# A change to a kernel

A Trainium2 kernel in Tile for eight cores. Each change is traced through the code before it is run; then its result is given, and at the end why.

## The inputs

From the reference program:

~~~python
D_MODEL = 1024
BATCH = 1
SEQ = 1024
DEPTH = 1
HEAD_DIM = 64
D_MIX = D_MODEL
DIFF_HEADS = (3 * D_MIX) // (8 * HEAD_DIM)
DIFF_DV = HEAD_DIM
DIFF_DK = HEAD_DIM // 2
DSA_HEADS = (3 * D_MIX) // (8 * HEAD_DIM)
DSA_DH = HEAD_DIM
DSA_LATENT = 2 * HEAD_DIM
N_IDX_HEADS = 8
D_IDX = 64
DSA_TOPK_MAX = 256
RET_HEADS = D_MIX // HEAD_DIM - DIFF_HEADS - DSA_HEADS
RET_DK = HEAD_DIM
RET_DV = HEAD_DIM
RET_CHUNK = 128
Q_BLOCK = 128
ROPE_BASE = 10000.0
NORM_EPS = 1e-6
NEG = -1e30
IDX_SCALE = (N_IDX_HEADS ** -0.5) * (D_IDX ** -0.5)
IN_SIZES = (
    DIFF_HEADS * 2 * DIFF_DK,
    DIFF_HEADS * 2 * DIFF_DK,
    DIFF_HEADS * DIFF_DV,
    DSA_HEADS * DSA_DH,
    DSA_LATENT,
    N_IDX_HEADS * D_IDX,
    D_IDX,
    N_IDX_HEADS,
    RET_HEADS * RET_DK,
    RET_HEADS * RET_DK,
    RET_HEADS * RET_DV,
    D_MIX,
)
IN_COLS = sum(IN_SIZES)
kernel_name = "hymba_style_diff_dsa_retention_trunk"
_drawn_inputs = setup_float32
def setup_float32(seed: int = 0) -> dict:
    key = jax.random.key(0)
    ks = jax.random.split(key, 11)
    f32 = jnp.float32
    x = jax.random.normal(ks[0], (BATCH, SEQ, D_MODEL), f32)
    attn_norm = 1.0 + 0.02 * jax.random.normal(ks[1], (DEPTH, D_MODEL), f32)
    w_in = jax.random.normal(ks[2], (DEPTH, D_MODEL, IN_COLS), f32) * D_MODEL ** -0.5
    diff_lambda = 0.1 * jax.random.normal(ks[3], (DEPTH, 4, DIFF_DK), f32)
    diff_norm = 1.0 + 0.02 * jax.random.normal(ks[4], (DEPTH, DIFF_DV), f32)
    kv_norm = 1.0 + 0.02 * jax.random.normal(ks[5], (DEPTH, DSA_LATENT), f32)
    w_uk = jax.random.normal(ks[6], (DEPTH, DSA_HEADS, DSA_DH, DSA_LATENT), f32) * DSA_LATENT ** -0.5
    w_uv = jax.random.normal(ks[7], (DEPTH, DSA_HEADS, DSA_LATENT, DSA_DH), f32) * DSA_LATENT ** -0.5
    ret_norm = 1.0 + 0.02 * jax.random.normal(ks[8], (DEPTH, RET_DV), f32)
    w_out = jax.random.normal(ks[9], (DEPTH, D_MIX, D_MODEL), f32) * (D_MIX ** -0.5) * (2 * DEPTH) ** -0.5
    final_norm = 1.0 + 0.02 * jax.random.normal(ks[10], (D_MODEL,), f32)
    return {"x": x, "attn_norm": attn_norm, "w_in": w_in, "diff_lambda": diff_lambda,
            "diff_norm": diff_norm, "kv_norm": kv_norm, "w_uk": w_uk, "w_uv": w_uv,
            "ret_norm": ret_norm, "w_out": w_out, "final_norm": final_norm}
def setup_float32(seed=0):
    import zlib
    import numpy as np
    out = dict(_drawn_inputs(seed))
    spreads = {}
    factors = {'attn_norm': 4.254,
     'diff_lambda': 3.831,
     'diff_norm': 8.0,
     'kv_norm': 8.0,
     'ret_norm': 8.0,
     'final_norm': 2.922}
    for name, (base, spread) in spreads.items():
        noise = np.random.default_rng([zlib.crc32(name.encode()), seed]).standard_normal(out[name].shape)
        drawn = base * np.exp(spread * noise) if base else spread * noise
        out[name] = __import__('jax').numpy.asarray(drawn.astype(out[name].dtype))
    for name, factor in factors.items():
        out[name] = (out[name] * factor).astype(out[name].dtype)
    return out
def setup_inputs():
    return {k: jnp.asarray(v).astype(jnp.bfloat16) for k, v in setup_float32(0).items()}
~~~

## The kernel

This version passes the check below. Parts that the changes do not touch are left out, as marked.

~~~python
import math
import ml_dtypes
import numpy as np
import concourse.bass as bass
from concourse import mybir
BF = mybir.dt.bfloat16
F32 = mybir.dt.float32
FH = mybir.dt.float16
A = mybir.AluOpType
AF = mybir.ActivationFunctionType
AX = mybir.AxisListType
NB = 16
C_DQ, C_DK, C_DV, C_SQ, C_CKV, C_IQ, C_IK, C_IW = 0, 384, 768, 1152, 1536, 1664, 2176, 2240
C_RQ, C_RK, C_RV, C_G, C_END = 2248, 2504, 2760, 3016, 4040
EPS = 1e-6
NEG = -1e30
def input_shard_spec():
    return {}
def tables():
    S = 1024
# ... lines 21 to 30 left out
    for c in range(8):
        tok = key[c]
        ks = key.reshape(-1)
# ... lines 34 to 43 left out
def kernel(tc, ins, outs):
    nc = tc.nc
    V, S, P, T = nc.vector, nc.scalar, nc.gpsimd, nc.tensor
    ALL = [list(range(8))]
# ... lines 48 to 53 left out
    with contextlib.ExitStack() as es:
        sb = es.enter_context(tc.sbuf_pool(name="sb", bufs=1))
        wk = es.enter_context(tc.sbuf_pool(name="wk", bufs=2))
        ps = es.enter_context(tc.psum_pool(name="ps", bufs=2))
        ET = mybir.EngineType
        def t_(shape, dt=F32, name=None, tag=None):
            return sb.tile(shape, dt, name=name, tag=tag or name)
        def mm(shape=(128, 512), dt=F32, name="mm"):
            return ps.tile(list(shape), dt, name=name, tag="mm", bufs=2)
        def acc(shape=(128, 512), dt=F32, name="acc"):
            return ps.tile(list(shape), dt, name=name, tag="acc", bufs=2)
        def s2():
            return ps.tile([128, 2, 512], F32, name="s2", tag="s2", bufs=2)
        ld = nc.sync.dma_start
        xv = ins["x"][0].rearrange("(j r i) d -> r j i d", j=8, r=8, i=NB)
        wv = ins["w_in"][0].rearrange("(k p) c -> p k c", p=128)
# ... lines 70 to 72 left out
        def wload(w, c0, c1, k0, k1):
            ld(out=w[:, k0:k1, :], in_=wv[:, k0:k1, c0:c1])
        def after(w, dep):
            V.tensor_copy(w, dep)
        es.enter_context(tc.manual_schedule(engines={ET.PE, ET.Activation, ET.DVE, ET.Pool, ET.SP}))
        ik_all = t_([128, 8, 2, 128], BF, "ik_all")
        c1 = tc.collective(replica_groups=ALL, shared_outs=[ik_all[:]], sems=1)
        cc1 = c1.__enter__()
        wA = wtile("wA", C_CKV, C_RQ)
        wload(wA, C_CKV, C_RQ, 0, 2)
        idf = t_([128, 128], F32, "idf")
        ld(out=idf[:], in_=ident_d[:])
        gcol8 = t_([8, 128], BF, "gcol8")
        ld(out=gcol8[:], in_=ins["attn_norm"][0].rearrange("(k p) -> k p", p=128))
        pid = nc.sync.partition_id()
        x_sb = t_([128, 1024], BF, "x_sb")
        ld(out=x_sb[:], in_=xv[bass.ds(pid, 1)].rearrange("r j i d -> (r j) i d"))
        wload(wA, C_CKV, C_RQ, 2, 5)
        wload(wA, C_CKV, C_RQ, 5, 8)
        fc = t_([128, 1536], F32, "fc")
        ld(out=fc[:, 0:1024], in_=ftab_d[bass.ds(pid, 1), :, 0:1024].rearrange("r p c -> (r p) c"))
        wB = wtile("wB", C_DK, C_SQ)
        wload(wB, C_DK, C_SQ, 0, 4)
        wload(wB, C_DK, C_SQ, 4, 8)
        small = t_([128, 1024 + 64 + 128 + 64 + 128], BF, "small")
        def bload(off, ap, n):
            ld(out=small[:, off:off + n], in_=ap.partition_broadcast(128))
# ... lines 100 to 104 left out
        ld(out=iot[:], in_=iot_d[:])
        bc = t_([128, 128 + NB], BF, "bc")
        ld(out=bc[:], in_=btab_d[bass.ds(pid, 1)].rearrange("r p c -> (r p) c"))
        wC = wtile("wC", C_RQ, C_G)
        wD = wtile("wD", C_DQ, C_DK)
        wE = wtile("wE", C_SQ, C_CKV)
        wG = wtile("wG", C_G, C_END)
        wO = t_([128, 8, 1024], BF, "wO")
        wuk = t_([128, 3, 128], BF, "wuk")
        wuv = t_([128, 6, 64], BF, "wuv")
        onesb = t_([128, 128], BF, "onesb")
        V.memset(onesb[:], 1.0)
        warm = t_([128, 512], BF, "warm")
        V.memset(warm[:], 0.0)
        S.activation(warm[0:1, 0:1], onesb[0:1, 0:1], AF.Exp)
# ... lines 120 to 127 stand in the diff
        mW = t_([128, 256], FH, "mW")
        iks = t_([128, 4, 64], BF, "iks")
        rqB = t_([128, 2, 2, 128], BF, "rqB")
        qD = t_([128, 4, 3, 128], FH, "qD")
        nmd = t_([128, 4, 96], BF, "nmd")
        V.memset(mT[96:128, 0:4, :], 1.0)
        V.memset(mV[:, 0:390], 1.0)
        V.memset(iks[:, 3, :], 0.0)
        V.memset(qD[:], 0.0)
        V.memset(rqB[:], 0.0)
        V.memset(nmd[:], 0.0)
        onesf = t_([128, 128], F32, "onesf")
        P.memset(onesf[:], 1.0)
        mhalf = t_([128, 16], F32, "mhalf")
        P.memset(mhalf[:], -0.5)
        epsc = t_([128, 1], F32, "epsc")
        P.memset(epsc[:], EPS)
# ... lines 145 to 148 left out
        pTs = [t_([128, 12, 128], FH, f"pT{k}") for k in range(4)]
        P.memset(pTs[3][:, :, 0:NB * 7], 0.0)
        P.memset(pTs[2][:, :, 0:NB * 6], 0.0)
        idb = t_([128, 128], BF, "idb")
        V.tensor_copy(idb[:], idf[:])
        idh = t_([128, 128], FH, "idh")
        V.tensor_copy(idh[:], idf[:])
        def rstd(out, ssq, scale, n):
            P.tensor_scalar(out, ssq, scale, EPS, A.mult, A.add)
            P.tensor_tensor(out, out, mhalf[:, :n], A.pow)
# ... lines 159 to 165 left out
        for _ in range(9):
            T.matmul(wp[:], onesb[:], warm[:], start=True, stop=True)
        junk = t_([128, 1024], BF, "junk")
# ... lines 169 to 174 left out
        id6 = t_([128, 6, 128], BF, "id6")
        P.tensor_copy(id6[:], idb[:].unsqueeze(1).to_broadcast([128, 6, 128]))
        xg = t_([128, 8, 128], F32, "xg")
        xh = t_([128, 8, 128], BF, "xh")
        xl = t_([128, 8, 128], BF, "xl")
        uT = t_([128, 8, 128], FH, "uT")
# ... lines 181 to 204 left out
        V.tensor_copy(iks[:, 0:2, :], ikf[:].unsqueeze(1).to_broadcast([128, 2, 64]))
        V.tensor_tensor(iks[:, 2, :], ikf[:], iks[:, 0, :], A.subtract)
        V.tensor_tensor(uT[:], xg[:], rb[:, :128].unsqueeze(1).to_broadcast([128, 8, 128]), A.mult)
        ikt = acc((128, 2, 128), BF, "ikt")
        for a in range(2):
            T.transpose(ikt[:, a, :], iks[:, 2 * a:2 * a + 2, :].rearrange("p a b -> p (a b)"), idb[:])
        iproj(iq_p, C_IQ, C_IK, 1, range(2, 8))
        ik_mine = t_([128, 2, 128], BF, "ik_mine")
        S.copy(ik_mine[:], ikt[:])
        n1 = cc1.remote_dma_broadcast_einops(ik_all[:].rearrange("p r a t -> p r (a t)"), ik_mine[:].rearrange("p a t -> p (a t)"),
                                             remote_sem=cc1.sems[0], repeat="R p f -> S p R f")
        cc1.wait_inc(cc1.sems[0], n1, acquire=[ik_all[:]])
        c1.__exit__(None, None, None)
        aT = t_([128, 8, 4, 128], FH, "aT", "wA")
        aV = t_([128, 8, 518], FH, "aV")
        c2 = tc.collective(replica_groups=ALL, shared_outs=[aT[:], aV[:]], sems=2)
        P.memset(pTs[1][:, :, 0:NB * 5], 0.0)
        P.memset(pTs[0][:, :, 0:NB * 4], 0.0)
        aw = t_([128, 8], F32, "aw")
        V.tensor_single_scalar(aw[:], ikw[:], -1.0, A.mult)
# ... lines 225 to 238 stand in the diff
        iqT = t_([128, 8, 128], BF, "iqT")
        csq = t_([128, 1], F32, "csq")
        S.activation(junk[:, 0:128], ck_p[:, 0:128], AF.Square, accum_out=csq[:])
# ... lines 242 to 319 stand in the diff
            k, c = (kA, c) if c < 4 else (kR, c - 5)
            return k[0:p1, c, j].rearrange("p r i -> p (r i)")
        rng = t_([128, 1], F32, "rng")
        V.tensor_tensor(rng[:], mx[:], lo[:], A.subtract)
        stp = t_([128, NR], F32, "stp")
        V.tensor_scalar(stp[:], c3[:], rng[:], None, A.mult)
        nst = t_([128, NR], F32, "nst")
        V.tensor_single_scalar(nst[:], stp[:], -1.0, A.mult)
        cnt = t_([128, 1], F32, "cnt")
        an = t_([128, 1], F32, "an")
        n2 = t_([128, 1], F32, "n2")
        mm_ = t_([128, 1], F32, "mm_")
        base = t_([128, 2], F32, "base")
        t1 = t_([128, 1], F32, "t1")
        V.scalar_tensor_tensor(n2[:], stp[:, 0:1], -2.0, lo[:], A.mult, A.subtract)
        V.tensor_tensor(t1[:], lo[:], stp[:, 0:1], A.add)
        def probes(r):
            S.activation(jf[:], score[:], AF.Sign, bias=n2[:], accum_out=an[:])
            V.tensor_scalar(jb[:], score[:], t1[:], None, A.is_ge, A.add, accum_out=cnt[:])
            V.scalar_tensor_tensor(base[:, 0:1], stp[:, r:r + 1], -2.0 / 3 if r < NR - 1 else -1.25, t1[:], A.mult, A.add)
            V.scalar_tensor_tensor(base[:, 1:2], stp[:, r:r + 1], 1.0 / 3 if r < NR - 1 else 1.25, t1[:], A.mult, A.subtract)
        def narrow(r):
            V.tensor_single_scalar(an[:], an[:], -512.0, A.is_ge)
            V.scalar_tensor_tensor(mm_[:], cnt[:], 256.0, an[:], A.is_ge, A.add)
            V.scalar_tensor_tensor(n2[:], mm_[:], nst[:, r:r + 1], base[:, 1:2], A.mult, A.add)
            V.scalar_tensor_tensor(t1[:], mm_[:], stp[:, r:r + 1], base[:, 0:1], A.mult, A.add)
        acd = t_([128, 12, 128], BF, "acd")
        def diff_scores(j, pr, p1):
            n = 128 - NB * j
            sp = s2()
            for b in range(2):
                c = 2 * pr + b
                T.matmul(sp[:, b, 0:3 * n], kT(c, j, p1), qD[0:p1, c, :, NB * j:128], start=True, stop=False)
                T.matmul(sp[:, b, 0:3 * n].rearrange("p (a t) -> p a t", a=3)[:, :, 0:NB], bc[:, 0:128],
                         id6[:, 0:3, NB * j:NB * j + NB], start=False, stop=True)
            return sp[:, :, 0:3 * n].rearrange("p b (a t) -> p b a t", a=3)
        def diff_max(j, pr):
            sv = diff_scores(j, pr, 96)
            dst = acd[:, 6 * pr:6 * pr + 6, NB * j:128].rearrange("p (b a) t -> p b a t", b=2)
# ... lines 359 to 365 stand in the diff
            if do[pr] is None:
                do[pr] = acc()
            sv = diff_scores(j, pr, 128)
            S.activation(pT[:, 6 * pr:6 * pr + 6, NB * j:128].rearrange("p (b a) t -> p b a t", b=2), sv, AF.Exp)
        def diff_pv(j, pr):
            pT = pTs[j % 4]
            for m in range(6):
                h = 3 * pr + m // 2
                T.matmul(do[pr][:, m * 65:(m + 1) * 65], pT[:, 6 * pr + m, :], aV[:, j, h * 65:h * 65 + 65],
                         start=(j == 7 and m == 0), stop=(j == 0), skip_group_check=True)
        rT = t_([128, 8, 4, 128], BF, "rT", "wC")
        def ret_scores(j):
            n = 128 - NB * j
            if j:
                P.memset(rT[:, j, :, 0:NB * j], 0.0)
            rp = mm()
            for c in range(2):
                T.matmul(rp[:, c * 2 * n:(c + 1) * 2 * n], kT(5 + c, j), rqB[:, c, :, NB * j:128], start=True, stop=True)
            S.copy(rT[:, j, :, NB * j:128], rp[:, 0:4 * n].rearrange("p (h t) -> p h t", h=4))
            dgv = rT[:, j, :, NB * j:NB * j + NB]
            P.tensor_tensor(dgv, dgv, bc[:, 128:].unsqueeze(1).to_broadcast([128, 4, NB]), A.mult)
# ... lines 387 to 404 stand in the diff
            ss = wk.tile([128, 6], F32, name="ss")
            V.tensor_reduce(ss[:, 0:n], sq2[:, 0:n], AX.X, A.add)
            rstd(ss[:, 0:n], ss[:, 0:n], 1.0 / 64, n)
            P.tensor_tensor(sq2[:, 0:n], o, gate, A.mult)
            P.tensor_tensor(dst, sq2[:, 0:n], ss[:, 0:n].unsqueeze(2).to_broadcast([128, n, 64]), A.mult)
        nv = t_([128, 2, 64], F32, "nv")
        lv = small[:, 1280:1408].rearrange("p (a b d) -> p a b d", a=2, b=2)
        lp = t_([128, 2, 32], F32, "lp")
        ls = t_([128, 2], F32, "ls")
        nlam = t_([128, 1], F32, "nlam")
        P.tensor_single_scalar(nv[:, 0, :], small[:, 1024:1088], 0.5 * 0.8, A.mult)
        P.tensor_single_scalar(nv[:, 1, :], small[:, 1216:1280], 0.5, A.mult)
        P.tensor_tensor(lp[:], lv[:, :, 0], lv[:, :, 1], A.mult)
        rqk = t_([128, 8, 2, 32], F32, "rqk")
        cosT = fc[:, 1024:1280].rearrange("p (h d) -> p h d", h=8)
        sinT = fc[:, 1280:1536].rearrange("p (h d) -> p h d", h=8)
# ... lines 421 to 426 left out
        def rotate(q):
            P.tensor_tensor(ra[:, q], rqk[:, q, 0], cosT[:, q], A.mult)
            P.tensor_tensor(rb1[:, q], rqk[:, q, 1], sinT[:, q], A.mult)
            P.tensor_tensor(ro[:, q, 0], ra[:, q], rb1[:, q], A.subtract)
            P.tensor_tensor(ra2[:, q], rqk[:, q, 0], sinT[:, q], A.mult)
            P.tensor_tensor(rb2[:, q], rqk[:, q, 1], cosT[:, q], A.mult)
            P.tensor_tensor(ro[:, q, 1], ra2[:, q], rb2[:, q], A.add)
        def p_sq():
            sq_p = mm()
            for c in range(3):
                for k in range(8):
                    T.matmul(sq_p[:, c * 128:(c + 1) * 128], wE[:, k, c * 128:(c + 1) * 128], uT[:, k, :],
                             start=(k == 0), stop=(k == 7))
            S.copy(sqT[:], sq_p[:, 0:384].rearrange("p (c t) -> p c t", c=3))
        def p_ql():
            for g in range(2):
                ql_p = mm()
                for m in range(3):
                    h = 2 * m + g
                    p0 = (h % 2) * 64
# ... lines 447 to 492 stand in the diff
        S.copy(mR[:], rt[:])
        r4, r5 = cc3.sems
        n4 = cc3.remote_dma_broadcast_einops(aR[:].rearrange("p r a t -> p r (a t)"), mR[:].rearrange("p a t -> p (a t)"),
                                             remote_sem=r4, repeat="R p f -> S p R f")
        n5 = cc3.remote_dma_broadcast_einops(aW[:], mW[:], remote_sem=r5, repeat="R (j i) f -> S (R i) j f",
                                             sizes={"j": 8, "i": NB})
# ... lines 499 to 511 stand in the diff
                c = 2 * pr + b
# ... lines 513 to 547 stand in the diff
        for a in range(2):
# ... lines 549 to 558 stand in the diff
        V.tensor_scalar(e_[:], an[:], 0.5, 256.5, A.mult, A.add)
        few = t_([128, 1], F32, "few")
        V.tensor_scalar(few[:], e_[:], -0.25, -1e29, A.is_lt, A.mult)
        V.tensor_single_scalar(e_[:], e_[:], 0.5, A.max)
        pen = t_([128, 8], F32, "pen")
        V.tensor_scalar(pen[:], iot[:], e_[:], -10 * NEG, A.is_gt, A.mult)
        V.tensor_tensor(pen[:], z8[:], pen[:], A.add)
        nthr = t_([128, 1], F32, "nthr")
        V.tensor_reduce(nthr[:], pen[:], AX.X, A.min)
        thr = t_([128, 1], F32, "thr")
# ... lines 569 to 673 stand in the diff
                T.matmul(ro_p[:, h * 64:(h + 1) * 64], rT[:, j, h, :], aW[:, j, h * 64:(h + 1) * 64],
# ... lines 675 to 736 stand in the diff
        nn = []
        for g in range(2):
            nn.append(cc4.remote_dma_broadcast_einops(oa[:, :, g, :], om[:, g, :], remote_sem=cc4.sems[g],
                                                      repeat="R (j i) f -> S (R i) j f", sizes={"j": 8, "i": NB}))
        for g in range(2):
            cc4.wait_inc(cc4.sems[g], nn[g], acquire=[oa[:, :, g, :]])
        c4.__exit__(None, None, None)
        for g in range(2):
            ld(out=ov[:, :, g, :], in_=oa[:, :, g, :])
~~~

## The check

Each version is built for the chip and then run in the instruction-level simulator with its race detector on. The run must end, and the outputs must be finite and agree with the reference within bounds. A version can fail by a data race, a semaphore race, a deadlock, NaN or inf, wrong values, a read of memory that it has not written, or a refusal by the build. The simulator fills memory that was never written with NaN and refuses most reads of bytes that still belong to an earlier tile. Tile gives a tile its slot at its first write; tiles of one tag take their slots in the order in which the code first writes them, while other ready work may be reordered; a deadlock over slots is found when the kernel is built.

## Change 1, to the kernel above

~~~diff
--- before.py
+++ after.py
@@ -120,8 +120,8 @@
         wp = acc()
         for _ in range(11):
             T.matmul(wp[:], onesb[:], warm[:], start=True, stop=True)
-        twos = t_([128, 128], FH, "twos")
-        V.memset(twos[:], 2.0)
+        eighth = t_([128, 1], FH, "eighth")
+        V.memset(eighth[:], 0.125)
         mT = t_([128, 4, 128], FH, "mT")
         mV = t_([128, 518], FH, "mV")
         mR = t_([128, 2, 128], BF, "mR")
@@ -225,14 +225,18 @@
         V.tensor_tensor(aw[:], aw[:], ikw[:], A.max)
         sg = t_([128, 8], F32, "sg")
         S.activation(sg[:], ikw[:], AF.Sign)
+        cbp = t_([128, 1024], BF, "cbp")
+        S.mul(cbp[:], fc[:, 0:1024], -2.0)
         iqs = t_([128, 8, 2, 64], BF, "iqs")
         iqv = iq_p[:].rearrange("p (h d) -> p h d", h=8)
         S.copy(iqs[:, :, 0, :], iqv)
+        after(wD[0:1, 0, 0:1], iqs[0:1, 0, 0, 0:1])
         V.tensor_tensor(iqs[:, :, 1, :], iqv, iqs[:, :, 0, :], A.subtract)
         ck_p = mm()
         for k in range(8):
             T.matmul(ck_p[:, 0:128], uT[:, k, :], wA[:, k, 0:128], start=(k == 0), stop=(k == 7))
         cc2 = c2.__enter__()
+        wload(wD, C_DQ, C_DK, 0, 8)
         iqt = acc((128, 8, 128), BF, "iqt")
         for h in range(8):
             T.transpose(iqt[:, h, :], iqs[:, h].rearrange("p a d -> p (a d)"), idb[:])
@@ -242,78 +246,75 @@
         crs = t_([128, 1], F32, "crs")
         rstd(crs[:], csq[:], 1.0 / 128, 1)
         S.copy(iqT[:], iqt[:])
+        V.scalar_tensor_tensor(mV[:, 390:518], ck_p[:, 0:128], crs[:], small[:, 1088:1216], A.mult, A.mult)
         dk_p = mm()
         for c in range(4):
             for k in range(8):
                 T.matmul(dk_p[0:96, c * 128:(c + 1) * 128], wB[:, k, c * 96:(c + 1) * 96], uT[:, k, :],
                          start=(k == 0), stop=(k == 7))
         S.copy(mT[0:96, 0:4, :], dk_p[0:96, :].rearrange("p (c t) -> p c t", c=4))
-        score = t_([128, 1024], F32, "score")
-        def head(h):
-            sp = s2()
-            for g in range(2):
-                T.matmul(sp[:, g, :], iqT[:, h, :], ik_all[:, g * 4:g * 4 + 4, 0, :], start=True, stop=False)
-                T.matmul(sp[:, g, :], iqT[:, h, :], ik_all[:, g * 4:g * 4 + 4, 1, :], start=False, stop=True)
-            rl = wk.tile([128, 1024], F32, name="rl")
-            S.activation(rl[:], sp[:].rearrange("p a b -> p (a b)"), AF.Relu, scale=aw[:, h:h + 1])
-            if h == 7:
-                S.mul(rls[:], rl[:], sg[:, 7:8])
-            else:
-                V.scalar_tensor_tensor(score[:], rl[:], sg[:, h:h + 1], fc[:, 0:1024] if h == 0 else score[:], A.mult, A.add)
-        rls = t_([128, 1024], F32, "rls")
-        head(0)
-        head(7)
-        dv_p = mm()
-        for k in range(8):
-            T.matmul(dv_p[:, 0:384], uT[:, k, :], wB[:, k, 384:768], start=(k == 0), stop=(k == 7))
-        S.copy(mV[:, 0:390].rearrange("p (h e) -> p h e", h=6)[:, :, 0:64], dv_p[:, 0:384].rearrange("p (h e) -> p h e", h=6))
-        V.scalar_tensor_tensor(mV[:, 390:518], ck_p[:, 0:128], crs[:], small[:, 1088:1216], A.mult, A.mult)
+        after(wC[0:1, 0, 0:1], mT[0:1, 0, 0:1])
         r2, r3 = cc2.sems
-        n2 = cc2.remote_dma_broadcast_einops(aT[:].rearrange("p r a t -> p r (a t)"), mT[:].rearrange("p a t -> p (a t)"),
-                                             remote_sem=r2, repeat="R p f -> S p R f")
-        n3 = cc2.remote_dma_broadcast_einops(aV[:], mV[:], remote_sem=r3, repeat="R (j i) f -> S (R i) j f",
-                                             sizes={"j": 8, "i": NB})
-        cc2.wait_inc(r2, n2, acquire=[aT[:]])
-        cc2.wait_inc(r3, n3, acquire=[aV[:]])
-        c2.__exit__(None, None, None)
-        aR = t_([128, 8, 2, 128], BF, "aR", "xg")
-        aW = t_([128, 8, 256], FH, "aW")
-        co3 = tc.collective(replica_groups=ALL, shared_outs=[aR[:], aW[:]], sems=2)
-        cc3 = co3.__enter__()
-        after(wD[0:1, 0, 0:1], mV[0:1, 0:1])
-        wload(wD, C_DQ, C_DK, 0, 8)
+        n2_ = cc2.remote_dma_broadcast_einops(aT[:].rearrange("p r a t -> p r (a t)"), mT[:].rearrange("p a t -> p (a t)"),
+                                              remote_sem=r2, repeat="R p f -> S p R f")
         ld(out=fc[:, 1024:1536], in_=ftab_d[bass.ds(pid, 1), :, 1024:1536].rearrange("r p c -> (r p) c"))
         wload(wC, C_RQ, C_G, 0, 4)
         wload(wC, C_RQ, C_G, 4, 8)
         wload(wE, C_SQ, C_CKV, 0, 8)
         ld(out=wuk[:], in_=ins["w_uk"][0].rearrange("(c p) d r -> (p d) c r", p=2))
         ld(out=wuv[:], in_=ins["w_uv"][0].rearrange("h r d -> r h d"))
-        for g in range(2):
-            ld(out=wG[:, 4 * g:4 * g + 4, :], in_=wv[:, 4 * g:4 * g + 4, C_G:C_END])
+        score = t_([128, 1024], F32, "score")
+        rls = t_([128, 1024], F32, "rls")
+        sums = {0: score, 1: score, 2: score, 3: rls, 4: score, 5: rls, 6: score}
+        def head(h):
+            sp = s2()
+            for g in range(2):
+                T.matmul(sp[:, g, :], iqT[:, h, :], ik_all[:, g * 4:g * 4 + 4, 0, :], start=True, stop=False)
+                T.matmul(sp[:, g, :], iqT[:, h, :], ik_all[:, g * 4:g * 4 + 4, 1, :], start=False, stop=True)
+            rl = rls if h == 7 else wk.tile([128, 1024], F32, name="rl")
+            S.activation(rl[:], sp[:].rearrange("p a b -> p (a b)"), AF.Relu, scale=aw[:, h:h + 1])
+            if h == 7:
+                P.tensor_scalar(rls[:], rls[:], sg[:, 7:8], None, A.mult)
+            else:
+                o = sums[h]
+                V.scalar_tensor_tensor(o[:], rl[:], sg[:, h:h + 1], fc[:, 0:1024] if h == 0 else o[:], A.mult, A.add)
+        for h in (0, 1, 7, 2, 3, 4, 5, 6):
+            head(h)
         kA = t_([128, 4, 8, 8, NB], FH, "kA", "wB")
         kR = t_([128, 2, 8, 8, NB], BF, "kR")
         def reorder(dst, src):
             P.tensor_copy(dst, src.rearrange("p r (j i) -> p j r i", j=8))
         for c in range(4):
             reorder(kA[:, c], aT[:, :, c, :])
-        for h in range(1, 6):
-            head(h)
         dq_p = acc()
         for c in range(4):
             for k in range(8):
                 T.matmul(dq_p[0:96, c * 128:(c + 1) * 128], wD[:, k, c * 96:(c + 1) * 96], uT[:, k, :],
                          start=(k == 0), stop=(k == 7))
-        head(6)
         for a in range(3):
             S.mul(qD[a * 32:a * 32 + 32, :, a, :], dq_p[a * 32:a * 32 + 32, :].rearrange("p (c t) -> p c t", c=4), 32 ** -0.5)
-        cbp = t_([128, 1024], BF, "cbp")
-        S.mul(cbp[:], fc[:, 0:1024], -2.0)
+        dv_p = mm()
+        for k in range(8):
+            T.matmul(dv_p[:, 0:384], uT[:, k, :], wB[:, k, 384:768], start=(k == 0), stop=(k == 7))
+        S.copy(mV[:, 0:390].rearrange("p (h e) -> p h e", h=6)[:, :, 0:64], dv_p[:, 0:384].rearrange("p (h e) -> p h e", h=6))
+        n3_ = cc2.remote_dma_broadcast_einops(aV[:], mV[:], remote_sem=r3, repeat="R (j i) f -> S (R i) j f",
+                                              sizes={"j": 8, "i": NB})
+        cc2.wait_inc(r2, n2_, acquire=[aT[:]])
+        cc2.wait_inc(r3, n3_, acquire=[aV[:]])
+        c2.__exit__(None, None, None)
+        aR = t_([128, 8, 2, 128], BF, "aR", "xg")
+        aW = t_([128, 8, 256], FH, "aW")
+        co3 = tc.collective(replica_groups=ALL, shared_outs=[aR[:], aW[:]], sems=2)
+        cc3 = co3.__enter__()
         mx = t_([128, 1], F32, "mx")
         V.tensor_tensor_reduce(score[:], score[:], rls[:], 1.0, -1e37, A.add, A.max, mx[:])
         lo = t_([128, 1], F32, "lo")
         jf = junk
         jb = t_([128, 1024], BF, "jb", "xl")
         V.tensor_tensor_reduce(jf[:], score[:], cbp[:], 1.0, 1e30, A.add, A.min, lo[:])
+        after(wG[0:1, 0, 0:1], mV[0:1, 0:1])
+        for g in range(2):
+            ld(out=wG[:, 4 * g:4 * g + 4, :], in_=wv[:, 4 * g:4 * g + 4, C_G:C_END])
         def kT(c, j, p1=128):
             if c == 4:
                 return cT[:, j, :]
@@ -359,7 +360,9 @@
             if j == 0:
                 S.copy(dst, sv)
             else:
-                V.tensor_tensor(dst, sv, dst, A.max)
+                tv = wk.tile([128, 2, 3, 128 - NB * j], BF, name="rl")
+                S.copy(tv[:], sv)
+                V.tensor_tensor(dst, tv[:], dst, A.max)
         do = [None, None]
         def diff_exp(j, pr):
             pT = pTs[j % 4]
@@ -387,18 +390,16 @@
         sqT = t_([128, 3, 128], FH, "sqT")
         qlT = t_([128, 6, 128], FH, "qlT")
         cT = t_([128, 8, 128], FH, "cT", "iqs")
-        gts = t_([128, 640], F32, "gts")
-        gbT = t_([128, 3, 128], F32, "gbT")
-        y = t_([128, 640], FH, "y")
+        gts = t_([128, 1024], F32, "gts")
+        y = t_([128, 1024], FH, "y")
         yT = t_([128, 8, 128], FH, "yT", "iqT")
-        def gate_rows(g, c0, c1):
+        def gate_rows(g):
             gp = mm()
-            n = c1 - c0
             for k in range(8):
-                T.matmul(gp[:, 0:n], uT[:, k, :], wG[:, k, c0:c1], start=(k == 0), stop=(k == 7))
-            th_ = wk.tile([128, 384], F32, name="th_")
-            S.activation(th_[:, 0:n], gp[:, 0:n], AF.Tanh, scale=0.5)
-            V.scalar_tensor_tensor(gts[:, g * 384:g * 384 + n], th_[:, 0:n], 1.0, gp[:, 0:n], A.add, A.mult)
+                T.matmul(gp[:], uT[:, k, :], wG[:, k, g * 512:(g + 1) * 512], start=(k == 0), stop=(k == 7))
+            th_ = wk.tile([128, 512], F32, name="rl")
+            S.activation(th_[:], gp[:], AF.Tanh, scale=0.5)
+            V.scalar_tensor_tensor(gts[:, g * 512:(g + 1) * 512], th_[:], 1.0, gp[:], A.add, A.mult)
         def head_norm(o, n, gate, dst):
             sq2 = wk.tile([128, 6, 64], F32, name="sq2")
             P.tensor_tensor(sq2[:, 0:n], o, o, A.mult)
@@ -447,46 +448,45 @@
                     T.matmul(ql_p[:, m * 128:(m + 1) * 128], wuk[p0:p0 + 64, h // 2, :], sqT[p0:p0 + 64, h // 2, :],
                              start=True, stop=True)
                 S.mul(qlT[:, g:6:2, :], ql_p[:, 0:384].rearrange("p (h t) -> p h t", h=3), 64 ** -0.5)
-        diff_max(0, 0)
-        diff_max(0, 1)
-        V.tensor_reduce(ls[:], lp[:], AX.X, A.add)
-        probes(0)
-        diff_max(1, 0)
-        diff_max(1, 1)
-        diff_max(2, 0)
-        narrow(0)
-        probes(1)
-        diff_max(2, 1)
-        diff_max(3, 0)
-        diff_max(3, 1)
-        narrow(1)
-        probes(2)
+        units = [(j, pr) for j in range(8) for pr in range(2)]
+        pos = [0]
+        def maxes(n):
+            for j, pr in units[pos[0]:pos[0] + n]:
+                diff_max(j, pr)
+            pos[0] += n
+        eu = [(j, pr) for j in range(7, -1, -1) for pr in range(2)]
+        epos = [0, 0]
+        def exps(n):
+            for _ in range(n):
+                if epos[0] < 16:
+                    diff_exp(*eu[epos[0]])
+                    epos[0] += 1
+                while epos[1] < epos[0] - 2:
+                    diff_pv(*eu[epos[1]])
+                    epos[1] += 1
+        def pvs():
+            while epos[1] < epos[0]:
+                diff_pv(*eu[epos[1]])
+                epos[1] += 1
         rqk_p = mm()
         for k in range(8):
             T.matmul(rqk_p[:], uT[:, k, :], wC[:, k, 0:512], start=(k == 0), stop=(k == 7))
+        maxes(2)
         S.copy(rqk[:], rqk_p[:].rearrange("p (h a d) -> p h a d", h=8, a=2))
         rotate(slice(4, 8))
-        diff_max(4, 0)
-        diff_max(4, 1)
-        diff_max(5, 0)
-        narrow(2)
-        probes(3)
+        probes(0)
+        V.tensor_reduce(ls[:], lp[:], AX.X, A.add)
+        maxes(3)
         rv_p = mm()
         for k in range(8):
             T.matmul(rv_p[:, 0:256], uT[:, k, :], wC[:, k, 512:768], start=(k == 0), stop=(k == 7))
         S.copy(mW[:], rv_p[:, 0:256])
-        diff_max(5, 1)
-        diff_max(6, 0)
-        diff_max(6, 1)
-        diff_max(7, 0)
-        diff_max(7, 1)
-        narrow(3)
-        probes(4)
-        at = ps.tile([128, 12, 128], BF, name="at", tag="s2", bufs=2)
-        for m in range(12):
-            T.transpose(at[:, m, :], acd[:, m, :], idb[:])
-        V.tensor_reduce(nmd[:, :, 0:67:33], at[:].rearrange("p (c a) t -> p c a t", c=4), AX.X, A.max, negate=True)
-        narrow(4)
+        narrow(0)
+        probes(1)
+        maxes(4)
+        narrow(1)
+        probes(2)
+        maxes(4)
         rt = mm((128, 2, 128), BF, "rt")
         for c in range(2):
             T.transpose(rt[:, c, :], rof[:, 256 + c * 128:384 + c * 128], idb[:])
@@ -499,13 +499,24 @@
         cc3.wait_inc(r4, n4, acquire=[aR[:]])
         cc3.wait_inc(r5, n5, acquire=[aW[:]])
         co3.__exit__(None, None, None)
-        rotate(slice(0, 4))
         for g in range(2):
             P.tensor_copy(wO[0:1, 4 * g, 0:1], mR[0:1, 0, 0:1])
             ld(out=wO[:, 4 * g:4 * g + 4, :], in_=wov[:, 4 * g:4 * g + 4, :])
         bload(0, ins["final_norm"][:], 1024)
-        probes(5)
+        rotate(slice(0, 4))
+        narrow(2)
+        probes(3)
+        maxes(3)
         p_sq()
+        narrow(3)
+        probes(4)
+        p_ql()
+        at = ps.tile([128, 12, 128], BF, name="at", tag="s2", bufs=2)
+        for m in range(12):
+            T.transpose(at[:, m, :], acd[:, m, :], idb[:])
+        V.tensor_reduce(nmd[:, :, 0:67:33], at[:].rearrange("p (c a) t -> p c a t", c=4), AX.X, A.max, negate=True)
+        gate_rows(0)
+        narrow(4)
         for pr in range(2):
             np_ = s2()
             for b in range(2):
@@ -513,35 +524,24 @@
                 for a in range(3):
                     T.matmul(np_[96:128, b, a * 128:(a + 1) * 128], nmd[:, c, a * 32:(a + 1) * 32], idb[:], start=True, stop=True)
             S.copy(qD[96:128, 2 * pr:2 * pr + 2, :, :], np_[96:128, :, 0:384].rearrange("p b (a t) -> p b a t", a=3))
+        probes(5)
+        exps(1)
+        gate_rows(1)
         narrow(5)
         probes(6)
-        diff_exp(7, 0)
-        diff_exp(7, 1)
-        p_ql()
-        diff_exp(6, 0)
-        diff_pv(7, 0)
-        narrow(6)
-        probes(7)
-        diff_exp(6, 1)
-        diff_pv(7, 1)
-        diff_exp(5, 0)
-        diff_pv(6, 0)
+        exps(2)
         ct = mm((128, 8, 128), FH, "ct")
         for j in range(8):
             T.transpose(ct[:, j, :], aV[:, j, 390:518], idh[:])
         S.copy(cT[:], ct[:])
-        narrow(7)
-        lo = t1
-        S.activation(jf[:], score[:], AF.Sign, bias=n2[:], accum_out=an[:])
-        z = t_([128, 1024], F32, "z", "ik_all")
-        V.tensor_scalar(z[:], score[:], lo[:], 3 * NEG, A.is_lt, A.mult)
-        V.tensor_tensor(z[:], z[:], score[:], A.subtract)
-        diff_exp(5, 1)
-        diff_pv(6, 1)
-        diff_exp(4, 0)
-        diff_pv(5, 0)
-        diff_exp(4, 1)
-        diff_pv(5, 1)
+        ga = gts[:, 0:384].rearrange("p (h d) -> p h d", h=6)
+        gb = gts[:, 384:768].rearrange("p (h d) -> p h d", h=6)
+        gc = gts[:, 768:1024].rearrange("p (h d) -> p h d", h=4)
+        P.tensor_tensor(gc, gc, nv[:, 1:2, :].to_broadcast([128, 4, 64]), A.mult)
+        P.tensor_tensor(ga, ga, nv[:, 0:1, :].to_broadcast([128, 6, 64]), A.mult)
+        narrow(6)
+        probes(7)
+        exps(2)
         rt2 = mm((128, 2, 128), BF, "rt2")
         for c in range(2):
             T.transpose(rt2[:, c, :], rof[:, c * 128:c * 128 + 128], idb[:])
@@ -549,10 +549,12 @@
             S.copy(rqB[a * 64:a * 64 + 64, :, a, :], rt2[a * 64:a * 64 + 64, :, :])
         for c in range(2):
             reorder(kR[:, c], aR[:, :, c, :])
-        diff_exp(3, 0)
-        diff_pv(4, 0)
-        diff_exp(3, 1)
-        diff_pv(4, 1)
+        narrow(7)
+        lo = t1
+        S.activation(jf[:], score[:], AF.Sign, bias=n2[:], accum_out=an[:])
+        z = t_([128, 1024], F32, "z", "ik_all")
+        V.tensor_scalar(z[:], score[:], lo[:], 3 * NEG, A.is_lt, A.mult)
+        V.tensor_tensor(z[:], z[:], score[:], A.subtract)
         z8 = t_([128, 8], F32, "z8")
         V.max(z8[:], z[:])
         e_ = t_([128, 1], F32, "e_")
@@ -569,105 +571,100 @@
         V.scalar_tensor_tensor(thr[:], nthr[:], -1.0, few[:], A.mult, A.add)
         maskb = t_([128, 8, 8, NB], BF, "maskb")
         V.tensor_scalar(maskb[:], score[:].rearrange("p (r j i) -> p j r i", r=8, j=8), thr[:], NEG, A.is_lt, A.mult)
-        diff_exp(2, 0)
-        diff_pv(3, 0)
-        diff_exp(2, 1)
-        diff_pv(3, 1)
+        exps(3)
+        ret_scores(0)
+        exps(1)
+        ret_scores(1)
+        exps(1)
+        ret_scores(2)
         S.activation(ls[:], ls[:], AF.Exp)
         P.tensor_tensor(nlam[:], ls[:, 1:2], ls[:, 0:1], A.subtract)
         P.tensor_single_scalar(nlam[:], nlam[:], -(0.8 - 0.6 * math.exp(0.0)), A.add)
-        diff_exp(1, 0)
-        diff_pv(2, 0)
-        diff_exp(1, 1)
-        diff_pv(2, 1)
         acs = t_([128, 6, 128], BF, "acs")
-        def dsa_scores(j, dm):
+        scA = t_([128, 2496], F32, "scA", "wA")
+        scB = t_([128, 960], F32, "scB", "wD")
+        sc = []
+        o = 0
+        for j in range(8):
+            if j == 4:
+                o = 0
+            n = 6 * (128 - NB * j)
+            sc.append((scA if j < 4 else scB)[:, o:o + n].rearrange("p (h t) -> p h t", h=6))
+            o += n
+        def dsa_max(j):
             n = 128 - NB * j
             sp = s2()
             mk = maskb[:, j].rearrange("p r i -> p (r i)")
             for b in range(2):
                 o = sp[:, b, 0:3 * n]
                 T.matmul(o, kT(4, j), qlT[:, 3 * b:3 * b + 3, NB * j:128], start=True, stop=False)
-                if dm is not None:
-                    T.matmul(o, onesb[:], dm[:, 3 * b:3 * b + 3, NB * j:128], start=False, stop=False)
                 T.matmul(o, mk, id6[:, 0:3, NB * j:128], start=False, stop=True)
-            return sp[:, :, 0:3 * n].rearrange("p b (a t) -> p b a t", a=3)
-        def dsa_max(j):
-            sv = dsa_scores(j, None)
+            sv = sp[:, :, 0:3 * n].rearrange("p b (a t) -> p b a t", a=3)
+            S.copy(sc[j].rearrange("p (b a) t -> p b a t", b=2), sv)
             dst = acs[:, :, NB * j:128].rearrange("p (b a) t -> p b a t", b=2)
             if j == 0:
-                S.copy(dst, sv)
+                V.tensor_copy(dst, sv)
             else:
                 V.tensor_tensor(dst, sv, dst, A.max)
-        dsa_max(0)
-        diff_exp(0, 0)
-        diff_pv(1, 0)
-        dsa_max(1)
-        diff_exp(0, 1)
-        diff_pv(1, 1)
-        dsa_max(2)
-        dsa_max(3)
-        ret_scores(0)
-        dsa_max(4)
-        ret_scores(1)
-        dsa_max(5)
-        diff_pv(0, 0)
-        dsa_max(6)
-        diff_pv(0, 1)
-        dsa_max(7)
-        ret_scores(2)
-        at2 = mm((128, 6, 128), BF, "at2")
-        for m in range(6):
-            T.transpose(at2[:, m, :], acs[:, m, :], idb[:])
+        for j in range(8):
+            if j in (1, 2, 3, 4, 5):
+                exps(1)
+            dsa_max(j)
+        exps(1)
+        pvs()
+        at2 = [None, None]
         nms = t_([128, 6], F32, "nms")
-        V.tensor_reduce(nms[:], at2[:], AX.X, A.max, negate=True)
         dm = t_([128, 6, 128], BF, "dm")
+        mb = s2()
         for b in range(2):
-            V.tensor_tensor(dm[:, 3 * b:3 * b + 3], id6[:, 0:3], nms[:, 3 * b:3 * b + 3].unsqueeze(2).to_broadcast([128, 3, 128]), A.mult)
-        ga = gts[:, 0:384].rearrange("p (h d) -> p h d", h=6)
-        gc = gts[:, 384:640].rearrange("p (h d) -> p h d", h=4)
-        gate_rows(0, 0, 384)
-        P.tensor_tensor(ga, ga, nv[:, 0:1, :].to_broadcast([128, 6, 64]), A.mult)
+            at2[b] = mm((128, 3, 128), BF, "at2")
+            for m in range(3):
+                T.transpose(at2[b][:, m, :], acs[:, 3 * b + m, :], idb[:])
+        for b in range(2):
+            h3 = slice(3 * b, 3 * b + 3)
+            V.tensor_reduce(nms[:, h3], at2[b][:], AX.X, A.max, negate=True)
+            V.tensor_tensor(dm[:, h3], id6[:, 0:3], nms[:, h3].unsqueeze(2).to_broadcast([128, 3, 128]), A.mult)
+            T.matmul(mb[:, b, 0:384], onesb[:], dm[:, h3], start=True, stop=True)
+        ol = s2()
+        lr = mm((128, 8))
+        def dsa_exp(j):
+            V.tensor_tensor(sc[j].rearrange("p (b a) t -> p b a t", b=2), sc[j].rearrange("p (b a) t -> p b a t", b=2),
+                            mb[:, :, 0:384].rearrange("p b (a t) -> p b a t", a=3)[:, :, :, NB * j:128], A.add)
+            S.activation(pTs[j % 4][:, 6 * (j // 4):6 * (j // 4) + 6, NB * j:128], sc[j], AF.Exp)
+        def dsa_pv(j):
+            pT = pTs[j % 4][:, 6 * (j // 4):6 * (j // 4) + 6]
+            for b in range(2):
+                T.matmul(ol[:, b, 0:384].rearrange("p (a t) -> p a t", a=3)[:, :, NB * j:128], aV[:, j, 390:518],
+                         pT[:, 3 * b:3 * b + 3, NB * j:128], start=(j == 0), stop=(j == 7), skip_group_check=True)
+            q0 = (0, 0, 0, 0, 64, 64, 96, 96)[j]
+            for h in range(6):
+                T.matmul(lr[q0:128, h:h + 1], pT[:, h, q0:128], eighth[:], start=(j == 0 and h == 0), stop=(j == 7),
+                         skip_group_check=True)
+        for j, q0 in ((5, 64), (7, 96)):
+            P.memset(pTs[j % 4][:, 6:12, q0:NB * j], 0.0)
+        dsa_exp(0)
+        dsa_exp(1)
+        for j in range(3, 8):
+            ret_scores(j)
+        dsa_pv(0)
         rd = t_([128, 2, 6], F32, "rd")
-        dt1 = t_([128, 2, 6, 64], F32, "dt1", "wD")
+        dt1 = t_([128, 2, 6, 64], F32, "dt1", "wE")
+        dsa_exp(2)
         for pr in range(2):
             dov = do[pr][:, 0:390].rearrange("p (m e) -> p m e", e=65)
             V.reciprocal(rd[:, pr], dov[:, :, 64])
+        for pr in range(2):
             rdo = rd[:, pr].rearrange("p (h c) -> p h c", c=2)[:, :, 1]
             V.tensor_scalar(rdo, rdo, nlam[:], None, A.mult)
+        dsa_pv(1)
+        dsa_exp(3)
+        for pr in range(2):
+            dov = do[pr][:, 0:390].rearrange("p (m e) -> p m e", e=65)
             V.tensor_tensor(dt1[:, pr], dov[:, :, 0:64], rd[:, pr].unsqueeze(2).to_broadcast([128, 6, 64]), A.mult)
+        dsa_pv(2)
         od = t_([128, 6, 64], F32, "od")
         dtv = dt1[:].rearrange("p b (h c) d -> p (b h) c d", c=2)
-        V.tensor_tensor(od[:], dtv[:, :, 0], dtv[:, :, 1], A.add)
-        gate_rows(1, 768, 1024)
-        P.tensor_tensor(gc, gc, nv[:, 1:2, :].to_broadcast([128, 4, 64]), A.mult)
-        gp = mm()
-        for c in range(3):
-            for k in range(8):
-                T.matmul(gp[:, c * 128:(c + 1) * 128], wG[:, k, 384 + c * 128:384 + (c + 1) * 128], uT[:, k, :],
-                         start=(k == 0), stop=(k == 7))
-        th_ = wk.tile([128, 384], F32, name="th_")
-        S.activation(th_[:], gp[:, 0:384], AF.Tanh, scale=0.5)
-        V.scalar_tensor_tensor(gbT[:].rearrange("p c t -> p (c t)"), th_[:], 1.0, gp[:, 0:384], A.add, A.mult)
-        for j in range(3, 8):
-            ret_scores(j)
-        head_norm(od[:], 6, ga, y[:, 0:384].rearrange("p (h d) -> p h d", h=6))
-        ol = [acc(), acc()]
-        lb = [None, None]
-        def dsa_exp(j):
-            n = 128 - NB * j
-            sv = dsa_scores(j, dm)
-            S.activation(pTs[j % 4][:, 0:6, 0:n].rearrange("p (b a) t -> p b a t", b=2), sv, AF.Exp)
-        def dsa_pv(j, which):
-            n = 128 - NB * j
-            for b in range(2):
-                if which == 1 and lb[b] is None:
-                    lb[b] = mm()
-                o, w = ((ol, aV[:, j, 390:518]), (lb, twos[:]))[which]
-                T.matmul(o[b][:, 0:384].rearrange("p (a t) -> p a t", a=3)[:, :, NB * j:128], w,
-                         pTs[j % 4][:, 3 * b:3 * b + 3, 0:n], start=(j == 0), stop=(j == 7), skip_group_check=True)
-        dsa_exp(0)
-        dsa_exp(1)
+        P.tensor_tensor(od[:], dtv[:, :, 0], dtv[:, :, 1], A.add)
         ro_p = mm()
         for j in range(8):
             for h in range(4):
@@ -675,62 +672,59 @@
                          start=(j == 0 and h == 0), stop=(j == 7), skip_group_check=True)
         orr = t_([128, 4, 64], F32, "orr")
         S.copy(orr[:], ro_p[:, 0:256].rearrange("p (h d) -> p h d", h=4))
-        head_norm(orr[:], 4, gc, y[:, 384:640].rearrange("p (h d) -> p h d", h=4))
+        dsa_exp(4)
+        dsa_pv(3)
+        head_norm(od[:], 6, ga, y[:, 0:384].rearrange("p (h d) -> p h d", h=6))
+        dsa_exp(5)
+        dsa_pv(4)
+        head_norm(orr[:], 4, gc, y[:, 768:1024].rearrange("p (h d) -> p h d", h=4))
         oa = t_([128, 8, 2, 512], BF, "oa", "wG")
         c4 = tc.collective(replica_groups=ALL, shared_outs=[oa[:]], sems=2)
         cc4 = c4.__enter__()
-        for j in range(2):
-            dsa_pv(j, 0)
-            dsa_pv(j, 1)
+        dsa_exp(6)
+        dsa_pv(5)
+        dsa_exp(7)
+        dsa_pv(6)
+        dsa_pv(7)
+        op = [acc(), acc()]
+        for g in range(2):
+            T.matmul(op[g][:], idb[:], x_sb[:, g * 512:(g + 1) * 512], start=True, stop=False)
+        def ytrans(ks):
+            yt = mm((128, 3, 128), FH, "yt")
+            for i, k in enumerate(ks):
+                T.transpose(yt[:, i, :], y[:, k * 128:(k + 1) * 128], idh[:])
+            S.copy(yT[:, ks[0]:ks[-1] + 1, :], yt[:, 0:len(ks), :])
+        def oproj(ks, last=False):
+            for g in range(2):
+                for k in ks:
+                    T.matmul(op[g][:], yT[:, k, :], wO[:, k, g * 512:(g + 1) * 512], start=False, stop=(last and k == ks[-1]))
         olT = t_([128, 6, 128], FH, "olT")
-        rl2 = t_([128, 2, 3, 128], F32, "rlb", "wE")
-        def divide(b, q0, q1):
-            lv_ = lb[b][:, 0:384].rearrange("p (a t) -> p a t", a=3)[:, :, q0:q1]
-            ov_ = ol[b][:, 0:384].rearrange("p (a t) -> p a t", a=3)[:, :, q0:q1]
-            V.reciprocal(rl2[:, b, :, q0:q1], lv_)
-            V.tensor_tensor(olT[:, 3 * b:3 * b + 3, q0:q1], ov_, rl2[:, b, :, q0:q1], A.mult)
-        for j in range(2, 8):
-            dsa_exp(j)
-            dsa_pv(j, 0)
-            dsa_pv(j, 1)
-            if j == 3:
-                divide(0, 0, 64)
-                divide(1, 0, 64)
-            elif j == 5:
-                divide(0, 64, 96)
-                divide(1, 64, 96)
-        divide(0, 96, 128)
-        divide(1, 96, 128)
-        yt = ps.tile([128, 5, 128], FH, name="yt", tag="s2", bufs=2)
-        for k in range(5):
-            T.transpose(yt[:, k, :], y[:, k * 128:(k + 1) * 128], idh[:])
-        S.copy(yT[:, 0:3, :], yt[:, 0:3, :])
-        S.copy(yT[:, 6:8, :], yt[:, 3:5, :])
-        op = s2()
+        for b in range(2):
+            S.mul(olT[:, 3 * b:3 * b + 3], ol[:, b, 0:384].rearrange("p (a t) -> p a t", a=3), 0.0625)
+        rl = t_([128, 6], F32, "rl_")
+        V.reciprocal(rl[:], lr[:, 0:6])
+        V.tensor_tensor(gb, gb, rl[:].unsqueeze(2).to_broadcast([128, 6, 64]), A.mult)
+        ob = mm()
+        for h in range(6):
+            T.matmul(ob[:, h * 64:h * 64 + 64], olT[:, h, :], wuv[:, h, :], start=True, stop=True, skip_group_check=True)
+        V.tensor_tensor(y[:, 384:768].rearrange("p (h d) -> p h d", h=6), ob[:, 0:384].rearrange("p (h d) -> p h d", h=6), gb, A.mult)
+        ytrans((0, 1, 2))
+        oproj((0, 1, 2))
+        ytrans((6, 7))
+        oproj((6, 7))
+        ytrans((3, 4, 5))
+        oproj((3, 4, 5), True)
+        fsq = t_([128, 3], F32, "fsq")
+        hn = t_([128, 1024], F32, "hn", "score")
+        om = t_([128, 2, 512], BF, "om", "xh")
+        frs = t_([128, 1], F32, "frs")
         for g in range(2):
-            T.matmul(op[:, g, :], idb[:], x_sb[:, g * 512:(g + 1) * 512], start=True, stop=False)
-        def oproj(k):
-            for g in range(2):
-                T.matmul(op[:, g, :], yT[:, k, :], wO[:, k, g * 512:(g + 1) * 512], start=False, stop=(k == 5))
-        for k in (0, 1, 2, 6, 7):
-            oproj(k)
-        ob = acc()
-        for h in range(6):
-            p0 = (h % 2) * 64
-            T.matmul(ob[p0:p0 + 64, (h // 2) * 128:(h // 2) * 128 + 128], wuv[:, h, :], olT[:, h, :], start=True, stop=True,
-                     skip_group_check=True)
-        for c in range(3):
-            V.tensor_tensor(yT[:, 3 + c, :], ob[:, c * 128:(c + 1) * 128], gbT[:, c, :], A.mult)
-        for k in (3, 4, 5):
-            oproj(k)
-        fsq = t_([128, 1], F32, "fsq")
-        S.activation(junk[:], op[:].rearrange("p a b -> p (a b)"), AF.Square, accum_out=fsq[:])
-        hn = t_([128, 1024], F32, "hn", "score")
-        for g in range(2):
-            V.tensor_tensor(hn[:, g * 512:(g + 1) * 512], op[:, g, :], small[:, g * 512:(g + 1) * 512], A.mult)
-        frs = t_([128, 1], F32, "frs")
-        rstd(frs[:], fsq[:], 1.0 / 1024, 1)
-        om = t_([128, 2, 512], BF, "om", "xh")
+            S.activation(junk[:, g * 512:(g + 1) * 512], op[g][:], AF.Square, accum_out=fsq[:, g:g + 1])
+            V.tensor_tensor(hn[:, g * 512:(g + 1) * 512], op[g][:], small[:, g * 512:(g + 1) * 512], A.mult)
+            if g == 0:
+                V.tensor_scalar(fsq[:, 2:3], fsq[:, 0:1], 1.0 / 1024, EPS, A.mult, A.add)
+        V.scalar_tensor_tensor(frs[:], fsq[:, 1:2], 1.0 / 1024, fsq[:, 2:3], A.mult, A.add)
+        P.tensor_tensor(frs[:], frs[:], mhalf[:, 0:1], A.pow)
         V.tensor_scalar(om[:, 0], hn[:, 0:512], frs[:], None, A.mult)
         S.mul(om[:, 1], hn[:, 512:1024], frs[:])
         ov = outs[0][0].rearrange("(j p) (g d) -> p j g d", p=128, g=2)
~~~

### Trace

**Step 1. Hunks in order.**
- `twos` becomes `eighth` ([128,1] FH).
- `cbp` moves up. The `wD` stub and its load move to either side of `cc2 = c2.__enter__()`.
- The `mV` latent write moves up. The `aT` send is renamed `n2_`. Loads of `wC`, `wE`, `wuk`, `wuv` come earlier. Heads split into sums in `score` and `rls`, order (0,1,7,2,...,6). `kA` and `reorder` follow; then `dq_p`, `dv_p`, the `aV` send, both `cc2.wait_inc` calls and `c2.__exit__`.
- `diff_max` copies through `tv` (tag "rl"). Gates go to a 1024-wide `gts`, `y`.
- Diff work is driven by `maxes`, `exps`, `pvs`.
- DSA keeps its scores in `scA` (tag "wA") and `scB` (tag "wD"), exponentiates from there, and sums rows in `lr` (tag "mm").
- The output tail uses two `acc` banks, `ytrans` and `oproj(ks)`.

**Step 2. Early loads.** `after(wD[0:1, 0, 0:1], iqs[...])` writes one `wD` element on Vector; the load then overwrites it, a write-after-write that Tile tracks. `dq_p` reads `wD` afterwards. `wC` uses `mT` the same way, and `wG` uses `mV`, whose writes precede it. `fc[:, 0:1024]` was loaded at the top, so `cbp` reads written bytes. These close at their own load lines.

**Step 3. Heads.** Head 0 writes `score` from `fc`; head 1 adds to it. Head 7 writes `rls` by activation, then `P.tensor_scalar(rls[:], rls[:], sg[:, 7:8], None, A.mult)`, SBUF only, legal on Pool. Head 3, in the middle, adds into `rls` after that, as does 5; heads 2, 4, 6 add to `score`. `V.tensor_tensor_reduce(score[:], score[:], rls[:], ...)` joins them. All eight heads count once, so the sums agree.

**Step 4. `kA` over `wB`.** `kA` has tag "wB", yet `dv_p` reads `wB[:, k, 384:768]` later in the text than `reorder(kA[:, c], ...)`. Could slots deadlock? Pool's first `kA` write needs the release of `wB`, hence PE's `dv_p`. Ahead of `dv_p` on PE stand the heads and `dq_p`; those need activations, Vector sums and the `rls` scale, which is earlier on Pool. `dv_p`'s "mm" slot needs `ck_p` or `dk_p` freed; the release of `ck_p` rests on `crs`, also earlier on Pool. Nothing on that path needs a later Pool instruction, so there is no cycle: Pool simply stalls until `dv_p` ends.

**Step 5. Who orders the `aT` reads?** `aT` is in `shared_outs` of `c2`; its bytes come from all eight cores through `cc2.remote_dma_broadcast_einops(aT[:]..., remote_sem=r2, repeat="R p f -> S p R f")`. Arrival is known only by `r2`. Before the change the text ran: send, `cc2.wait_inc(r2, n2, acquire=[aT[:]])`, `c2.__exit__`, and only later `reorder(kA[:, c], aT[:, :, c, :])`.

After the change the order is: `n2_` send; heads; `reorder` for c = 0..3; `dq_p`; `dv_p`; `n3_` send; and only then `cc2.wait_inc(r2, n2_, acquire=[aT[:]])`. For c = 0 Pool reads `aT[:, 0:8, 0, :]`, eight rank slices, seven of them written by other cores; c = 3 reads the last column block. No wait on `r2` stands ahead of any of them in program order. Tile tracks dependencies in the order traced, so the acquire becomes a later access of `aT` and cannot hold earlier reads back.

Could something else order them? The stall of step 4 delays the Pool reads until this core's `dv_p` ends, but that says nothing of another core's send; a late core may still be computing `dk_p`. The local send's own completion covers at most this core's outgoing data. The Trainium skill's DMA page says the ordering an author has is the completion semaphore: only the full increment means the data has landed. The reads are therefore unordered against incoming remote writes on every schedule. The finding is a missing order, with stale `wA` bytes in that slot if arrival is late.

**Step 6. `aV` and the other collectives.** `aV` is read first by `diff_pv` and the `ct` transposes, after the `r3` wait. `aR` and `aW` are read after `cc3.wait_inc`. Only `aT` is taken early.

**Step 7. Counts in the diff phase.** `maxes` gets 2+3+4+4+3 = 16 units before `at`. `exps` gets 1+2+2+3+1+1, then five in the `dsa_max` loop, then one: 16; `pvs()` flushes the last two. `tv` at j = 7 is [128,2,3,16], matching `dst`. These agree.

**Step 8. Score buffers.** `scA` holds 6*(128+112+96+80) = 2496 and `scB` 6*(64+48+32+16) = 960 columns, exactly as allocated. 9984 bytes fit in the 11392 of "wA", and 3840 in the 6144 of "wD". `aT` and `wD` have had their last readers by then.

**Step 9. DSA row sums.** `lr` starts at j = 0, h = 0, clearing the bank's bits; h = 1..5 then overwrite clear columns and later j add. For j = 1 columns 0:16 of `pTs[1]` stay zero from its memset; for j = 5, q0 = 64 and the memset covers 64:80; for j = 7 it covers 96:112; j = 4 and j = 6 start at 64 and 96 exactly. Scale: `ol`/16 over l/8 gives ol/(2l), the half that `gb` lacks. Correct.

**Step 10. PSUM slots at the tail.** `mb` and `ol` hold both "s2" slots with no other "s2" request. `lr` keeps one "mm" slot while `ro_p` passes through the other. `op` takes the "acc" slots after `dt1` has read both `do`. Heads land in `y` at 0:384, 384:768 and 768:1024, matching the k groups of `ytrans`. No fault shows.

**Step 11. Weighing.** The remaining hunks trace clean. The fault of step 5 holds whatever the schedule: Pool reads `aT` with no wait on `r2` between the remote writes and the read. The long head sequence and the stall on `wB` make it likely that bytes have arrived in simulated time, so the race detector is the likelier first reporter; a refusal as unwritten or foreign bytes is the next possibility. The forecast is a data race on `aT`.

Verdict before the run: it fails with a data race (chance of passing: 9 in 100).

### Result

The version failed with a data race.

~~~text
concourse.bass_interp.WorkerRaceCondition: Worker process crashed during simulation: 2 (exit code 1), 5 (exit code 1), 6 (exit code 1), 7 (exit code 1)
Worker 2 raised bass_rust.RaceCondition: Multi-core race on aT_292: prior op issued by core 1, current op issued by core 1 (detected on core 1)
READ(aT_292) without proper synchronization with prior op WRITE(aT_292) that updates collective_1_88 to 2, but this READ only waited on collective_1_88 >= 0.
Prior Instruction I-371 :  PL RemoteDMABroadcastHostgenTriggerAnt wait:S[monotonic_255]>=R[Pool_monotonic_255_cnt] out=[dt.float16@aT_292_set:[[4096, 128], [1, 4096]]] in=[dt.float16@mT_161_set:[[512, 128], [1, 512]]] contiguous_bytes=1024 remote_sem=102 remote_sem_name=collective_1_88 local_sem_update=SyncUpdate(sync_type='semaphore', id=123, ant_name='DMAHOSTGEN3_88', update_mode='sem-add-imm', update_value=16, update_reg=None) src_stride_d=0 src_stride_i=262144 src_stride_j=0 dst_stride_s=1024 dst_stride_i=262144 dst_stride_j=0 dim_i=128 dim_j=1 dst_shared=False cce=0 cce_dtype=0 replica_gr [cut]
Current Instruction I-445 :  PL TensorCopy wait:S[PE_88]>=184 out=[dt.float16@kA_443_set:[[4096, 128], [1, 1024]]] in=[dt.float16@aT_292_set:[[4096, 128], [16, 8], [512, 8], [1, 16]]]  update:S[Pool_88]++1 layer=timed_kernel
Prior Instruction Traceback:
File "kernel.py", line 258, in kernel
n2_ = cc2.remote_dma_broadcast_einops(aT[:].rearrange("p r a t -> p r (a t)"), mT[:].rearrange("p a t -> p (a t)"),
~~~

## Trying a fix

Step 5 found this. On core 1, I-445 `TensorCopy` reads `aT_292` into `kA_443`, waiting only for `PE_88` >= 184 and not for `collective_1_88`, which I-371 raises to 2. The repair must declare the `r2` wait before `reorder`; the other acquires already precede their readers.

~~~diff
--- before.py
+++ after.py
@@ -258,4 +258,5 @@
         n2_ = cc2.remote_dma_broadcast_einops(aT[:].rearrange("p r a t -> p r (a t)"), mT[:].rearrange("p a t -> p (a t)"),
                                               remote_sem=r2, repeat="R p f -> S p R f")
+        cc2.wait_inc(r2, n2_, acquire=[aT[:]])
         ld(out=fc[:, 1024:1536], in_=ftab_d[bass.ds(pid, 1), :, 1024:1536].rearrange("r p c -> (r p) c"))
         wload(wC, C_RQ, C_G, 0, 4)
@@ -300,5 +301,4 @@
         n3_ = cc2.remote_dma_broadcast_einops(aV[:], mV[:], remote_sem=r3, repeat="R (j i) f -> S (R i) j f",
                                               sizes={"j": 8, "i": NB})
-        cc2.wait_inc(r2, n2_, acquire=[aT[:]])
         cc2.wait_inc(r3, n3_, acquire=[aV[:]])
         c2.__exit__(None, None, None)
~~~

With `aT` acquired right after its send, all four `reorder` copies wait for the full count on `r2`. The declaration itself holds no engine. The new risk is a deadlock, since the copies now hold Pool ahead of the `n3_` send; but every core issues its `n2_` send before its copies, so no cycle arises. A later value or ordering fault that the race hid remains possible, though the row-sum and slot arithmetic agrees. A pass is likely. Chance of passing: 84 in 100.

The patched version passed the check.

The run confirms that declaring the `r2` wait ahead of the four reorders removes the race, and that no deadlock arises from holding Pool ahead of the `n3_` send; the patched version was not run on a chip. The patch cures the fault, since the reorders are the first later accesses of `aT`. It gives up the unsafe early reads, and keeps every part of the change. The check reports no other place that needs mending.

## Why change 1 failed

The deciding rule, a settled fact of the tools, is that `wait_inc` executes nothing by default and makes this core's later accesses of the acquired buffer wait, not its earlier ones. In the kernel before the change the declaration stood above the reorders, and that protected them.

The Trainium skill's DMA page says that only the full semaphore increment shows the data landed. On a chip the same order is missing: a late peer can leave old bytes of the shared "wA" slot in `kA`, though no run on a chip was made.

The trace in hindsight. The forecast was right. Step 5 decided it, by listing the four reorders before the `r2` wait and noting that a later acquire cannot hold earlier reads. Recounted: `maxes` 2+3+4+4+3 = 16; `exps` 1+2+2+3+1+1+5+1 = 16; `scA` 9984 of 11392 bytes, `scB` 3840 of 6144. The result settles step 11's doubt over which report comes first: the race detector, not a refusal of bytes. Step 4's slot argument leans partly on left-out allocations, but the build did give a program, so no slot deadlock exists. The pass of the patched version shows that steps 7 to 10 hide no second fault that the simulator catches.

To carry over. When reads of a collective's shared buffer move earlier, check that the `wait_inc` naming that buffer in `acquire=` still stands above every one of them in program order, since it holds only later accesses.
